# A change to a kernel

A Trainium2 kernel in raw Bass. Each change is traced through the code before it is run; then its result is given, and at the end why.

## The inputs

From the reference program:

~~~python
D_MODEL = 1024
BATCH = 1
SEQ = 256
DEPTH = 2
MEM_LEN = 256
A_HEADS = 4
A_HEAD_DIM = 64
A_WIDTH = A_HEADS * A_HEAD_DIM
CHUNK = 128
MLA_HEADS = 8
MLA_NOPE = 64
MLA_ROPE = 32
MLA_V = 64
Q_LORA = 256
KV_LORA = 128
MLA_WIDTH = MLA_HEADS * MLA_V
Q_BLOCK = 128
ROPE_BASE = 10000.0
C_WIDTH = 256
CONV_W = 3
D_WIDTH = 256
POOL_WINDOWS = (2, 4, 8, 16)
D_GROUP = D_WIDTH // len(POOL_WINDOWS)
MIX_WIDTH = A_WIDTH + MLA_WIDTH + C_WIDTH + D_WIDTH
P_A = 2 * A_WIDTH
P_B = Q_LORA + KV_LORA + MLA_ROPE
P_C = 3 * C_WIDTH
P_D = D_WIDTH
P_IN = P_A + P_B + P_C + P_D
X_HEADS = 4
X_HEAD_DIM = D_MODEL // X_HEADS
N_EXPERTS = 16
N_GROUPS = 4
EXPERTS_PER_GROUP = N_EXPERTS // N_GROUPS
TOP_K = 2
D_FF_EXPERT = 256
ALPHA = (2 * DEPTH) ** 0.25
BETA = (8 * DEPTH) ** -0.25
EPS = 1e-6
kernel_name = "hybrid_headgroup_deepnorm_moe_trunk"
~~~

The reference program's inputs, by name, type and shape:

~~~text
x: float32 [1, 256, 1024]
mem: float32 [1, 256, 1024]
positions: int32 [1, 256]
w_in: float32 [2, 1024, 1952]
gmlp_v_norm_g: float32 [2, 256]
gmlp_w_s: float32 [2, 4, 128, 128]
gmlp_b_s: float32 [2, 4, 128]
mla_q_norm_g: float32 [2, 256]
mla_w_uq: float32 [2, 256, 768]
mla_kv_norm_g: float32 [2, 128]
mla_w_ukv: float32 [2, 128, 1024]
conv_w: float32 [2, 3, 256]
pool_w: float32 [2, 4, 64, 64]
pool_scale: float32 [2, 256]
w_out: float32 [2, 1280, 1024]
ln1_g: float32 [2, 1024]
ln1_b: float32 [2, 1024]
xattn_wq: float32 [2, 1024, 1024]
xattn_wk: float32 [2, 1024, 1024]
xattn_wv: float32 [2, 1024, 1024]
xattn_wo: float32 [2, 1024, 1024]
ln2_g: float32 [2, 1024]
ln2_b: float32 [2, 1024]
router_w: float32 [1024, 16]
router_b: float32 [16]
moe_w_gate: float32 [2, 16, 1024, 256]
moe_w_up: float32 [2, 16, 1024, 256]
moe_w_down: float32 [2, 16, 256, 1024]
ln3_g: float32 [2, 1024]
ln3_b: float32 [2, 1024]
~~~

## The kernel

This version passes the check below. Parts that the changes do not touch are left out, as marked.

~~~python
from contextlib import ExitStack
import numpy as np
import concourse.bass as bass
from concourse import mybir
F32 = mybir.dt.float32
F32R = mybir.dt.float32r
BF16 = mybir.dt.bfloat16
I32 = mybir.dt.int32
ALU = mybir.AluOpType
ACT = mybir.ActivationFunctionType
AX_X = mybir.AxisListType.X
P = 128
# ... lines 13 to 21 left out
EPS = 1e-6
# ... lines 23 to 32 left out
RAW_SLOTS = 6
SPLIT_SLOTS = 2
# ... lines 35 to 38 left out
U_OUT = U_K + K_EARLY
OUT_CHUNKS = [(6, 2), (0, 2), (8, 2), (2, 2), (4, 2)]
U_K_LATE = U_OUT + len(OUT_CHUNKS)
K_UNITS = [U_K, U_K + 1, U_K + 2, U_K_LATE]
U_V = U_K_LATE + 1
U_Q = U_V + 4
U_O = U_Q + 4
U_MOE = U_O + 4
# ... lines 47 to 53 left out
def ring_jobs():
# ... lines 55 to 69 left out
    jobs += [("xc0", "act"), ("xc1", "act"), ("rt0", "act"), ("xc2", "act"), ("xc3", "dve"), ("rt1", "act")]
    jobs += [(f"gb{i}", "act") for i in range(8)]
    return jobs
def hybrid_trunk_kernel(nc, x, mem, positions, w_in, gmlp_v_norm_g, gmlp_w_s, gmlp_b_s, mla_q_norm_g,
# ... lines 74 to 76 left out
    _, SEQ, D = x.shape
    DEPTH = w_in.shape[0]
    E = router_w.shape[1]
    T = SEQ // P
    DC = D // P
    MIX = w_out.shape[1]
    YC = MIX // P
    FF = moe_w_gate.shape[3]
    QL = mla_w_uq.shape[1]
    ALPHA = float((2 * DEPTH) ** 0.25)
    assert T == 2 and DC == 8 and YC == 10 and FF == 256 and E == 16 and QL == 256
    UNITS = U_MOE + 3 * E
    PAIRS = E // 2
    MOE = expert_units(E)
# ... lines 91 to 96 stand in the diff
    INDEX = {name: i for i, (name, _) in enumerate(JOBS)}
    unit_jobs = set(IN_UNITS) | {f"xk{i}" for i in range(4)} | {f"xq{i}" for i in range(4)}
    ACT_LAYER = sum(by == "act" for _, by in JOBS)
    DVE_LAYER = sum(by == "dve" for _, by in JOBS)
    MISC_LAYER = sum(n not in unit_jobs for n, _ in JOBS)
    PRO = 1
    def emptied(name, l):
        i = INDEX[name]
        by = JOBS[i][1]
        n = sum(b == by for _, b in JOBS[:i + 1])
        return (l * ACT_LAYER + n) if by == "act" else (l * DVE_LAYER + n + PRO)
    def misc_done(name, l):
        return l * MISC_LAYER + sum(n not in unit_jobs for n, _ in JOBS[:INDEX[name] + 1]) + PRO
    def used(u, l):
# ... lines 111 to 116 stand in the diff
    with ExitStack() as ctx:
        def sb(name, shape, dt=F32):
            return ctx.enter_context(nc.sbuf_tensor(name, shape, dt))
        def sem(name):
            return ctx.enter_context(nc.semaphore(name))
        raw = sb("raw", [P, RAW_SLOTS, 2048])
        W_HI = -(-nc.sbuf_base // 32) * 32
        w_hi = sb("w_hi", [P, SPLIT_SLOTS, 2048], F32R)
        w_lo = sb("w_lo", [P, SPLIT_SLOTS, 2048], F32R)
        w_raw = nc.alloc_sbuf_tensor_at("w_raw", [P, 2 * SPLIT_SLOTS, 2048], F32, offset=W_HI)
        X = sb("X", [P, T, D])
# ... lines 128 to 132 left out
        mem_kT = sb("mem_kT", [P, T * D])
        Y_HI = -(-nc.sbuf_base // 32) * 32
        y_hi = sb("y_hi", [P, YC, SEQ], F32R)
        y_lo = sb("y_lo", [P, YC, SEQ], F32R)
        ln_w = sb("ln_w", [P, 2, D])
# ... lines 138 to 164 left out
        bn = sb("bn", [P, T, 2, 6])
        mv = sb("mv", [P, T, 2])
        lv = sb("lv", [P, T])
        lr = sb("lr", [P, T])
        minus_mean = sb("minus_mean", [P, 1])
# ... lines 170 to 172 left out
        before = sb("before", [P, P])
# ... lines 174 to 181 left out
        def rounded(name, off, *shape):
            return nc.alloc_sbuf_tensor_at(name, [P, *shape], F32R, offset=ARENA + 4 * off)
# ... lines 184 to 215 left out
            return bass.AP(v.tensor, v.offset, [list(v.ap[0]), [KEY_AT[h + 1] - KEY_AT[h], n], [1, SEQ]])
        passed = at(0, D)
        mem_in = mem_kT[:].rearrange("p (t d) -> p t d", t=T)
# ... lines 219 to 224 stand in the diff
        xprobsT = at(8192, 2, 512)
        gbc = at(0, E, SEQ)
        m_th = at(4096, 512)
# ... lines 228 to 231 left out
        xn_hi = rounded("xn_hi", 0, T, DC, P)
        xn_lo = rounded("xn_lo", 2048, T, DC, P)
# ... lines 234 to 236 left out
        to_token = rounded("to_token", 6000, PAIRS, SEQ)
# ... lines 238 to 241 left out
        quad = ctx.enter_context(nc.psum_tensor("quad", [P, 4, 512], F32))
        def bank(name):
            return ring[:, INDEX[name] % 4, :]
        def to_slot(t):
            return (y_hi, y_lo)[t][:, 4:8, :].rearrange("p a b -> p (a b)")
        def gather_bank(q, r):
            return (quad if q else ring)[:, r, :]
# ... lines 249 to 254 left out
        def of_pair(e):
            return slice(EXPERT_SLOTS * (e % 2), EXPERT_SLOTS * (e % 2) + EXPERT_SLOTS)
# ... lines 257 to 260 left out
        split_done = sem("split_done")
        unit_used = sem("unit_used")
# ... lines 263 to 265 left out
        quad_free = sem("quad_free")
# ... lines 267 to 277 left out
        ln_full = sem("ln_full")
        ln_read = sem("ln_read")
        ln_var = sem("ln_var")
        ln_rstd = sem("ln_rstd")
        ln_sum = sem("ln_sum")
        ln_stats = sem("ln_stats")
        x_ready = sem("x_ready")
# ... lines 285 to 299 left out
        y_ready = sem("y_ready")
        mem_full = sem("mem_full")
        quad_ready = sem("quad_ready")
# ... lines 303 to 314 left out
        slot_gated = sem("slot_gated")
        to_token_done = sem("to_token_done")
        to_token_moved = sem("to_token_moved")
# ... lines 318 to 323 stand in the diff
        moe_done = sem("moe_done")
        moe_tanh = sem("moe_tanh")
# ... lines 326 to 330 left out
        def gate_unit(e):
            return U_MOE + MOE.index(("g", e))
        def up_unit(e):
            return U_MOE + MOE.index(("u", e))
        def down_unit(e):
            return U_MOE + MOE.index(("d", e))
        def slot_view(u):
            k = SLOT[u]
            if k < RAW_SLOTS:
                return raw[:, k, :]
            if k >= LENT:
                return mem_kT[:] if k == LENT else lent
# ... lines 343 to 349 stand in the diff
            return (dst[:, 1 % SPLIT_SLOTS, 0:DC * KV_COLS].rearrange("p (k n) -> p k n", k=DC),
                    raw[:, 1 % RAW_SLOTS, 0:DC * 160].rearrange("p (k n) -> p k n", k=DC))
        @block.sync
# ... lines 353 to 362 stand in the diff
                elif before_me:
                    sp.wait_ge(unit_used, used(before_me[-1], l))
                elif l:
                    sp.wait_ge(unit_used, used(USERS[SLOT[u]][-1], l - 1))
                sp.sem_inc(sp_passed, 1)
                n = int(np.prod(shape))
                dst = slot_view(u)[:, 0:n].rearrange("p (a b) -> p a b", a=shape[0])
                sp.dma_start(dst, src).then_inc(raw_full[SLOT[u]], 16)
            def by_columns(w, c0, n):
                return w[:, c0:c0 + n].rearrange("(p c) n -> p c n", c=DC)
            def expert(l, e, what, u):
                if what == "d":
                    load(u, l, moe_w_down[l, e].rearrange("(c p) n -> p c n", p=P), (2, D))
# ... lines 376 to 378 left out
            for t in range(T):
                sp.dma_start(X[:, t, :], x[0, t * P:(t + 1) * P, :]).then_inc(start_full, 16)
            for l in range(DEPTH):
# ... lines 382 to 387 left out
                for i, (c0, n) in enumerate(OUT_CHUNKS):
                    src = w_out[l, c0 * P:(c0 + n) * P, :].rearrange("(c p) n -> p c n", p=P)
                    load(U_OUT + i, l, src, (n, D))
                for i in range(K_EARLY, 4):
                    load(K_UNITS[i], l, by_columns(xattn_wk[l], 256 * i, 256), (DC, 256))
                for i in range(4):
                    load(U_V + i, l, xattn_wv[l].rearrange("(p c) n -> p c n", c=DC)[:, 2 * i:2 * i + 2, :], (2, D))
# ... lines 395 to 401 left out
            for t in range(T):
                sp.wait_ge(x_ready, T + 3 * T * DEPTH - T + t + 1)
                sp.dma_start(out[0, t * P:(t + 1) * P, :], X[:, t, :]).then_inc(stored, 16)
            sp.wait_ge(stored, 16 * T)
        SMALL_LAYER = 16 * 17
        @block.gpsimd
        def _(pool):
# ... lines 409 to 444 left out
            def load_lent(l):
                if l:
                    for k in (LENT + 1, LENT):
                        pool.wait_ge(unit_used, used(USERS[k][-1], l - 1))
# ... lines 449 to 453 left out
            for l in range(DEPTH):
                def load_ln(g, b, n):
                    if n:
# ... lines 457 to 468 stand in the diff
                                                ALU.pow).then_inc(ln_rstd, 1)
                load_ln(ln1_g[l], ln1_b[l], 3 * l)
# ... lines 471 to 473 left out
                                        channel_multiplier=1).then_inc(ws_masked, 1)
                pool.wait_ge(ms_ready, l + 1)
# ... lines 476 to 495 stand in the diff
                if a == 0:
                    act.wait_ge(raw_full[SLOT[u]], landed(u, l))
                    slot_free(u, l)
                s = slice(a * n // 2, (a + 1) * n // 2)
                nc.scalar.copy(unit_slot(u, 0, n)[:, s], raw[:, SLOT[u], s]).then_inc(hi_done, 1)
# ... lines 501 to 503 left out
            def hi_rotary(l):
                act.wait_ge(raw_full[1], landed(1, l))
                slot_free(1, l)
                h, r = kv_views(w_hi)
# ... lines 508 to 511 left out
            def move(name, l, dst, src, scale=1.0, unit=None):
                if unit is None:
                    act.wait_ge(misc_ready, misc_done(name, l))
                else:
                    act.wait_ge(unit_used, used(unit, l))
# ... lines 517 to 540 left out
            with nc.allow_non_contiguous_dma(reason="small vectors, one element a partition"):
                act.dma_start(pos_i.bitcast(I32), positions[0].partition_broadcast(P)).then_inc(pre_full, 16)
                act.dma_start(freq[:, 0:1], rope_freq.rearrange("(p a) -> p a", a=1)).then_inc(pre_full, 16)
# ... lines 544 to 550 stand in the diff
                act.drain().then_inc(ln_stats, 1)
            NORMAL = 2048
            size = {1: DC * 160}
            for l in range(DEPTH):
                def ahead(u):
                    hi(u + SPLIT_SLOTS, l, size.get(u + SPLIT_SLOTS, NORMAL))
# ... lines 557 to 579 left out
                for i in range(2):
                    act.wait_ge(misc_ready, misc_done(f"kn{i}", l))
                    nc.scalar.activation(keys_of(4 * i, slice(0, 64), 2), bank2(f"kn{i}")[0:64], ACT.Copy)
                    nc.scalar.activation(keys_of(4 * i + 2, slice(0, 64), 2), bank2(f"kn{i}")[64:P],
# ... lines 584 to 631 left out
                for t in range(T):
                    for a in range(2):
                        last = nc.scalar.copy(xv[:, t, 512 * a:512 * a + 512], quad[:, 2 * t + a, :])
                last.then_inc(values_moved, 1)
                def queries(i):
                    move(f"xq{i}", l, qT[:, 2 * i:2 * i + 2, :], bank2(f"xq{i}"), scale=256.0 ** -0.5, unit=U_Q + i)
# ... lines 638 to 649 left out
                ahead(U_Q)
                queries(1)
                ahead(U_Q + 1)
                x_exps(0)
                queries(2)
                ahead(U_Q + 2)
                x_exps(1)
                queries(3)
                ahead(U_Q + 3)
# ... lines 659 to 661 left out
                for h in range(X_HEADS):
                    if h + 1 < X_HEADS:
                        x_probs_t(h + 1)
# ... lines 665 to 671 stand in the diff
                def logits_exp(t):
                    act.wait_ge(misc_ready, misc_done(f"rt{t}", l))
                    nc.scalar.activation(rt[:, 1, t, :], bank(f"rt{t}")[:, 0:E], ACT.Exp, scale=-1.0).then_inc(act_emptied, 1)
                def rows_high(t):
# ... lines 676 to 681 stand in the diff
                rows_high(1)
                logits_exp(1)
                def layer_end():
                    if l + 1 < DEPTH:
                        hi(0, l + 1, NORMAL)
                    norm_stats(2, l)
# ... lines 688 to 690 left out
                def tanh(dst, src, e, n):
                    act.wait_ge(unit_used, used(gate_unit(e), l))
                    nc.scalar.activation(dst, src, ACT.Tanh, scale=0.5).then_inc(moe_tanh, n)
                act.wait_ge(fits_ready, l + 1)
                act.sem_inc(act_passed, 1)
                with act.If(act.value_load(fits[0:1, 0:1], min_val=0, max_val=1)):
                    act.sem_inc(act_emptied, 8)
# ... lines 698 to 707 left out
                    def out_high(j):
                        act.wait_ge(half_out, l * PAIRS + (j + 1))
                        for a in range(2):
                            if a:
                                act.wait_ge(unit_used, used(down_unit(2 * j + 1), l))
                            nc.scalar.copy(y_of(y_hi, j, a),
# ... lines 714 to 719 left out
                    for b in range(4):
                        last = nc.scalar.copy(to_token[:, 2 * b:2 * b + 2, :],
                                              quad[:, b, :].rearrange("p (a b) -> p a b", a=2))
                    last.then_inc(to_token_moved, 1)
# ... lines 724 to 732 left out
                with act.Else():
# ... lines 734 to 740 left out
                    act.sem_inc(gath_act, 8)
                    act.sem_inc(to_token_moved, 1)
                    act.sem_inc(turned_moved, PAIRS)
                    act.sem_inc(out_hi, 2 * PAIRS)
                    layer_end()
        @block.vector
        def _(dve):
            def lo_half(u, l, n, a):
                dve.wait_ge(hi_done, l * (2 * U_MOE) + (2 * u + a + 1))
# ... lines 750 to 752 left out
                if a == 1:
                    low.then_inc(split_done, 1)
# ... lines 755 to 757 left out
            def lo_rotary(l):
                dve.wait_ge(hi_done, l * (2 * U_MOE) + 4)
# ... lines 760 to 763 left out
                dve.drain().then_inc(split_done, 1)
            def x_low(name, l, n, halfway=None, x_hi=x_hi, x_lo=x_lo):
                for j in range(4):
# ... lines 767 to 771 left out
                    nc.vector.tensor_tensor(x_lo[s], bank(f"{name}{j}").rearrange("p (a b) -> p a b", a=4),
                                            x_hi[s].bitcast(F32), ALU.subtract).then_inc(dve_emptied, 1)
            def split_y(c, n, src):
                nc.vector.tensor_copy(y_hi[:, c:c + n, :], src)
                dve.drain()
                nc.vector.tensor_tensor(y_lo[:, c:c + n, :], src, y_hi[:, c:c + n, :].bitcast(F32),
                                        ALU.subtract).then_inc(y_ready, 1)
                dve.drain()
            def gelu_poly(z):
                nc.vector.tensor_tensor(gt, z, z, ALU.mult)
                dve.drain()
                nc.vector.tensor_scalar(gt, gt, GELU_CUBIC, 1.0, ALU.mult, ALU.add)
                dve.drain()
                nc.vector.tensor_tensor(gt, gt, z, ALU.mult).then_inc(gelu_arg, 1)
            def gelu_end(z, n, l):
                dve.wait_ge(gelu_tanh, l * 2 + (n + 1))
                nc.vector.scalar_tensor_tensor(z, th, 1.0, z, ALU.add, ALU.mult)
                dve.drain()
            def head_max(h, l):
# ... lines 791 to 795 left out
                nc.vector.tensor_tensor(diag, diag, mask, ALU.add)
# ... lines 797 to 800 left out
            def head_norm(h, l):
                dve.wait_ge(act_emptied, emptied(f"s{h}", l))
                nc.vector.reciprocal(srec[:, h, :], ssum[:, h, :])
                dve.drain()
                nc.vector.tensor_scalar(probs[:, h % 4, 0:128], probs[:, h % 4, 0:128], srec[:, h, 0:1], None, ALU.mult)
# ... lines 806 to 852 stand in the diff
            size = {1: DC * 160}
            for l in range(DEPTH):
                def split_pair(i):
                    dve.wait_ge(misc_ready, misc_done(f"pv{i}", l))
                    src = bank(f"pv{i}")[:, 0:SEQ]
                    nc.vector.tensor_copy(y_hi[:, 2 + i, :], src)
                    dve.drain()
                    nc.vector.tensor_tensor(y_lo[:, 2 + i, :], src, y_hi[:, 2 + i, :].bitcast(F32), ALU.subtract)
                    dve.drain().then_inc(dve_emptied, 1)
                    dve.drain().then_inc(y_ready, 1)
                def ahead(u):
                    lo(u + SPLIT_SLOTS, l, size.get(u + SPLIT_SLOTS, NORMAL))
                if l == 0:
# ... lines 866 to 876 left out
                    nc.vector.tensor_scalar(a1, a1, ROUND_MAGIC, None, ALU.add)
                    dve.drain()
                    nc.vector.tensor_scalar(a1, a1, ROUND_MAGIC, None, ALU.subtract)
                    dve.drain()
                    for part in (TURN_HI, TURN_MID, TURN_LO):
                        nc.vector.scalar_tensor_tensor(a0, a1, -part, a0, ALU.mult, ALU.add)
# ... lines 883 to 896 left out
                dve.wait_ge(unit_used, used(1, l))
# ... lines 898 to 919 left out
                nc.vector.tensor_scalar(ms[:, 0:2], bank("ssq")[:, 0:2], 1.0 / QL, EPS, ALU.mult,
                                        ALU.add).then_inc(dve_emptied, 1)
                dve.wait_ge(misc_ready, misc_done("ssk", l))
                nc.vector.tensor_scalar(ms[:, 2:4], bank("ssk")[:, 0:2], 1.0 / P, EPS, ALU.mult,
                                        ALU.add).then_inc(dve_emptied, 1)
# ... lines 925 to 1023 left out
                for k in range(1, CONV_W):
                    for c in range(2):
                        nc.vector.scalar_tensor_tensor(zc[:, c, :], chp[:, c, k:k + SEQ], cw[:, c, k:k + 1], zc[:, c, :],
                                                       ALU.mult, ALU.add)
# ... lines 1028 to 1043 left out
                split_y(8, 2, th)
                split_pair(2)
                ahead(U_OUT)
# ... lines 1047 to 1053 stand in the diff
                for i in range(2, 4):
                    ahead(U_V + i)
                def x_head_max(h):
# ... lines 1057 to 1067 left out
                ahead(U_Q)
                x_head_max(0)
                ahead(U_Q + 1)
                x_head_norm(0)
                x_head_max(1)
                ahead(U_Q + 2)
# ... lines 1074 to 1078 left out
                ahead(U_Q + 3)
                for h in range(X_HEADS):
                    dve.wait_ge(act_emptied, emptied(f"cpv{h}", l))
# ... lines 1082 to 1088 stand in the diff
                    dve.wait_ge(xn_hi_done, l * T + t + 1)
                    nc.vector.tensor_tensor(xn_lo[:, t, chunks, :],
                                            X[:, t, :].rearrange("p (q c) -> p c q", c=DC)[:, chunks, :],
                                            xn_hi[:, t, chunks, :].bitcast(F32), ALU.subtract).then_inc(xn_lo_done, 1)
                rows_low(0, slice(0, DC))
                dve.wait_ge(act_emptied, emptied("rt1", l))
                score, sel, rank, weight, grp, member = (rt[:, i] for i in range(1, 7))
                nc.vector.tensor_scalar(score, score, 1.0, None, ALU.add)
# ... lines 1097 to 1100 left out
                nc.vector.tensor_tensor(sel, score, rbb, ALU.add)
# ... lines 1102 to 1104 left out
                def ranks(v, r, n):
# ... lines 1106 to 1114 left out
                    nc.vector.tensor_tensor(a, a, b, ALU.add)
                    dve.drain()
                    nc.vector.tensor_reduce(r, a, AX_X, ALU.add)
# ... lines 1118 to 1144 left out
                nc.vector.scalar_tensor_tensor(halves[:, :, 2:4], of_pairs, 0.5, halves[:, :, 0:2].bitcast(F32), ALU.mult,
                                               ALU.subtract)
# ... lines 1147 to 1149 left out
                nc.vector.scalar_tensor_tensor(place[:].rearrange("p t e -> p (t e)"),
                                               member.rearrange("p t e -> p (t e)"), -float(P), counts[:, 0:T * E],
                                               ALU.mult, ALU.add)
# ... lines 1153 to 1162 left out
                rows_low(1, slice(0, DC // 2))
                rows_low(1, slice(DC // 2, DC))
                nc.vector.tensor_scalar(fits[:], grp[:, 0, 12:13], float(EXPERT_SLOTS), None, ALU.is_le)
                dve.drain().then_inc(fits_ready, 1)
                for q in range(1, E // PER_GROUP):
                    one_hot(q)
# ... lines 1169 to 1175 stand in the diff
                with dve.If(dve.value_load(fits[0:1, 0:1], min_val=0, max_val=1)):
                    def gather_move(q):
                        for r in (1, 3):
# ... lines 1179 to 1181 left out
                    def hidden(j):
                        t = s_t[:, j % 2, :]
                        dve.wait_ge(moe_tanh, l * E + 2 * (j + 1))
                        nc.vector.scalar_tensor_tensor(t, s_th[:, j % 2, :], 1.0, ring[:, 0, 0:FF], ALU.add,
                                                       ALU.mult).then_inc(gate_read, 2)
                        dve.drain()
                        dve.wait_ge(unit_used, used(up_unit(2 * j + 1), l))
                        nc.vector.scalar_tensor_tensor(t, t, slot_gates[:, j:j + 1], ring[:, 1, 0:FF], ALU.mult,
                                                       ALU.mult).then_inc(h_ready, 2)
                    def out_low(j):
                        for a in range(2):
                            dve.wait_ge(out_hi, l * 2 * PAIRS + (2 * j + a + 1))
                            last = nc.vector.tensor_tensor(y_of(y_lo, j, a),
                                                           out_bank(j, a).rearrange("p (a b) -> p a b", a=2),
                                                           y_of(y_hi, j, a).bitcast(F32), ALU.subtract)
                        last.then_inc(out_split, 1)
# ... lines 1198 to 1219 left out
                with dve.Else():
                    def hidden(e):
# ... lines 1222 to 1224 left out
                        nc.vector.scalar_tensor_tensor(t, m_th, 1.0, g, ALU.add, ALU.mult).then_inc(gate_read, 1)
                        dve.drain()
                        dve.wait_ge(unit_used, used(up_unit(e), l))
# ... lines 1228 to 1234 left out
                        if e >= 4:
                            dve.wait_ge(unit_used, used(down_unit(e - 4), l))
                        nc.vector.tensor_copy(y_hi[:, y, :], t2)
                        dve.drain()
                        nc.vector.tensor_tensor(y_lo[:, y, :], t2, y_hi[:, y, :].bitcast(F32),
                                                ALU.subtract).then_inc(h_ready, 1)
# ... lines 1241 to 1244 left out
                    dve.sem_inc(gath_dve, 8)
                    dve.sem_inc(out_split, PAIRS)
                    layer_end()
        @block.tensor
        def _(pe):
            mm = nc.tensor.matmul
            def free(name, l):
                i = INDEX[name]
                if i >= 4:
                    last, by = JOBS[i - 4]
                    pe.wait_ge(act_emptied if by == "act" else dve_emptied, emptied(last, l))
# ... lines 1256 to 1258 left out
            def three(out, a_hi, a_lo, b_hi, b_lo, first, last):
                mm(out, a_hi, b_hi, start=first, stop=False)
                mm(out, a_hi, b_lo, start=False, stop=False)
                return mm(out, a_lo, b_hi, start=False, stop=last)
            def unit_views(u, k, n):
                return (unit_slot(u, 0, k * n).rearrange("p (k n) -> p k n", k=k),
                        unit_slot(u, 1, k * n).rearrange("p (k n) -> p k n", k=k))
            def rows_out(out, u, cols, l, n=256, x_hi=x_hi, x_lo=x_lo):
                h, lw = unit_views(u, DC, n)
# ... lines 1268 to 1270 left out
            def project(name, u, l, *x_parts):
                pe.wait_ge(split_done, split(u, l))
# ... lines 1273 to 1275 left out
                r.then_inc(unit_used, 1)
            def into_quad(a_hi, a_lo, c0, n, u, l, first, last, values=False):
                pe.wait_ge(split_done, split(u, l))
                h, lw = unit_views(u, n, D)
                for t in range(T):
                    s = slice(t * P, (t + 1) * P)
                    for k in range(n):
                        for a in range(2):
                            r = three(quad[:, 2 * t + a, :], a_hi[:, c0 + k, s], a_lo[:, c0 + k, s],
                                      h[:, k, 512 * a:512 * a + 512], lw[:, k, 512 * a:512 * a + 512],
                                      first and k == 0, last and k == n - 1)
                    if last and t == 0 and not values:
                        r.then_inc(quad_ready, 1)
                r.then_inc(unit_used, 1)
            def keep_busy(name, l, n):
                o = free(name, l)
                for _ in range(n):
                    mm(o[:, 0:P], ident[:], ident[:], start=True, stop=True)
            def transpose_x(name, l, n, tiles=range(T)):
                for j in (2 * t + i for t in tiles for i in range(2)):
# ... lines 1296 to 1300 left out
                    else:
                        if n == 0 and j % 2 == 0:
                            keep_busy(f"{name}3", l, (12, 14)[t])
                        pe.wait_ge(x_ready, l * (3 * T) + (n * T + t + 1))
# ... lines 1305 to 1310 left out
            pe.sem_inc(misc_ready, PRO)
# ... lines 1312 to 1333 left out
            for l in range(DEPTH):
# ... lines 1335 to 1346 left out
                pe.wait_ge(split_done, split(1, l))
                o = free("ckv", l)
                rows_out(o[:, 0:SEQ], 1, lambda v: v[:, 0:P], l, n=KV_COLS)
                rows_out(o[:, SEQ:], 1, lambda v: v[:, KV_COLS - P:], l, n=KV_COLS).then_inc(unit_used, 1)
                pe.wait_ge(split_done, split(2, l))
                o = free("v", l)
                h, lw = unit_views(2, DC, 256)
# ... lines 1354 to 1358 left out
                r.then_inc(unit_used, 1)
# ... lines 1360 to 1444 left out
                pe.sem_inc(pe_passed, 1)
# ... lines 1446 to 1450 left out
                def out_unit(i, need):
                    c0, n = OUT_CHUNKS[i]
                    pe.wait_ge(y_ready, l * 11 + need)
# ... lines 1454 to 1464 left out
                pe.wait_ge(quad_free, l * (3 * T) + T)
# ... lines 1466 to 1487 left out
                def queries(i):
                    project(f"xq{i}", U_Q + i, l, xb_hi, xb_lo)
# ... lines 1490 to 1499 left out
                for h in range(X_HEADS):
# ... lines 1501 to 1504 left out
                    for c in range(2):
                        for m in range(2):
# ... lines 1507 to 1527 stand in the diff
                pe.wait_ge(dve_emptied, emptied("xc3", l))
                logits(1)
                keep_busy("gb1", l, 26)
# ... lines 1531 to 1539 left out
                keep_busy("gb1", l, 7)
                def gather(q):
                    pe.wait_ge(slots_ready, l * 4 + (q + 1))
                    for r in range(4):
                        for c in range(2):
                            o = gather_bank(q, r)[:, c * 2 * P:(c + 1) * 2 * P]
                            for t in range(T):
                                sl = to_slot(t)[:, 256 * q:256 * q + 256]
                                mm(o, xn_hi[:, t, 2 * r + c, :], sl, start=t == 0, stop=False)
                                last = mm(o, xn_lo[:, t, 2 * r + c, :], sl, start=False, stop=t == T - 1)
                        last.then_inc(gathered, 1)
                def gather_first():
                    one_hot = [to_slot(t)[:, 0:256] for t in range(T)]
                    def part(k, t, x_part, first=False, last=False):
                        o = gather_bank(0, k // 2)[:, (k % 2) * 2 * P:(k % 2 + 1) * 2 * P]
                        return mm(o, x_part[:, t, k, :], one_hot[t], start=first, stop=last)
                    def but_last(k):
                        part(k, 0, xn_hi, first=True)
                        part(k, 0, xn_lo)
                        part(k, 1, xn_hi)
# ... lines 1560 to 1563 left out
                    for h in range(2):
# ... lines 1565 to 1567 left out
                        for k in (4 * h + 1, 4 * h + 3):
                            but_last(k)
                            part(k, 1, xn_lo, last=True).then_inc(gathered, 1)
                pe.wait_ge(act_emptied, emptied("rt1", l))
                gather_first()
                pe.wait_ge(quad_free, l * (3 * T) + 2 * T)
                gather(1)
                pe.wait_ge(fits_ready, l + 1)
                pe.sem_inc(pe_passed, 1)
                with pe.If(pe.value_load(fits[0:1, 0:1], min_val=0, max_val=1)):
                    pe.sem_inc(misc_ready, 8)
# ... lines 1579 to 1594 left out
                    def pair_wait(units):
                        for u in units:
                            pe.wait_ge(raw_full[SLOT[u]], landed(u, l))
                        return [slot_view(u) for u in units]
                    def project_slots(j, b, unit):
# ... lines 1600 to 1605 left out
                        r.then_inc(unit_used, 2)
# ... lines 1607 to 1619 left out
                    def down(j):
# ... lines 1621 to 1632 left out
                        r.then_inc(unit_used, 2)
                    def scatter(j):
                        pe.wait_ge(out_split, l * PAIRS + (j + 1))
                        for t in range(T):
# ... lines 1637 to 1641 left out
                            if j == PAIRS - 1 and t == 0:
                                r.then_inc(quad_ready, 1)
# ... lines 1644 to 1670 left out
                    scatter(PAIRS - 1).then_inc(moe_done, 1)
                with pe.Else():
# ... lines 1673 to 1681 left out
                    def moe_in(b, u):
                        pe.wait_ge(raw_full[SLOT[u]], landed(u, l))
# ... lines 1684 to 1688 left out
                        r.then_inc(unit_used, 1)
                    def moe_down(e):
                        u = down_unit(e)
                        pe.wait_ge(h_ready, l * E + (e + 1))
                        pe.wait_ge(raw_full[SLOT[u]], landed(u, l))
                        w = slot_view(u).rearrange("p (c n) -> p c n", c=2)
                        for t in range(T):
# ... lines 1696 to 1702 left out
                            if e == E - 1 and t == 0:
                                r.then_inc(quad_ready, 1)
                        r.then_inc(unit_used, 1)
                    pe.wait_ge(act_emptied, emptied("gb7", l))
                    pe.wait_ge(quad_free, l * (3 * T) + 2 * T)
# ... lines 1708 to 1719 left out
                    pe.sem_inc(gathered, 8)
                    pe.sem_inc(slot_gated, 1)
                    pe.sem_inc(to_token_done, 1)
                    pe.sem_inc(turned, PAIRS)
                    pe.sem_inc(half_out, PAIRS)
                    pe.drain().then_inc(moe_done, 1)
# ... lines 1726 to 1757 left out
~~~

## The check

Each version is built for the chip and then run in the instruction-level simulator with its race detector on. The run must end, and the outputs must be finite and agree with the reference within bounds. A version can fail by a data race, a semaphore race, a deadlock, NaN or inf, wrong values, a read of memory that it has not written, or a refusal by the build. The simulator fills memory that was never written with NaN and refuses most reads of bytes that still belong to an earlier tile.

## Change 1, to the kernel above

~~~diff
--- before.py
+++ after.py
@@ -91,6 +91,7 @@
     LENT = RAW_SLOTS + 2 * SPLIT_SLOTS
     RING = LENT + 2
     SLOT = [u % RAW_SLOTS for u in range(U_MOE)] + [m % RING for m in range(3 * E)]
+    SPLIT_AT = [u % SPLIT_SLOTS for u in range(U_O + 2)] + [SPLIT_SLOTS, U_O % SPLIT_SLOTS]
     USERS = [[u for u in range(UNITS) if SLOT[u] == k] for k in range(RING)]
     JOBS = ring_jobs()
     assert len(JOBS) % 4 == 0, "the banks must come round with the layer"
@@ -111,6 +112,12 @@
         return l * UNITS + (u + 1)
     def split(u, l):
         return l * U_MOE + (u + 1)
+    BY_VECTOR = (1,)
+    def norms_of(l, i, chosen):
+        return l * len(chosen) + sum(j < i for j in chosen)
+    def var_made(l, i, t):
+        return 3 * l + i + norms_of(l, i, BY_VECTOR) + (t + 1)
+    BY_SCALAR = [i for i in range(3) if i not in BY_VECTOR]
     def landed(u, l):
         users = USERS[SLOT[u]]
         return 16 * (l * len(users) + users.index(u) + 1)
@@ -219,6 +226,8 @@
         xb_hi = rounded("xb_hi", 9216, DC, SEQ)
         xb_lo = rounded("xb_lo", 0, DC, SEQ)
         kT = mem_kT[:].rearrange("p (c n) -> p c n", c=DC)
+        wx_hi = rounded("wx_hi", 9216, 2048)
+        wx_lo = rounded("wx_lo", 0, 2048)
         xv = at(2048, T, D)
         qT = at(4096, DC, SEQ)
         xprobs = at(6144, 4, 512)
@@ -318,6 +327,7 @@
         turned = sem("turned")
         turned_moved = sem("turned_moved")
         gate_read = sem("gate_read")
+        half_ready = sem("half_ready")
         half_out = sem("half_out")
         out_hi = sem("out_hi")
         out_split = sem("out_split")
@@ -343,7 +353,9 @@
             k -= RAW_SLOTS
             return w_raw[:, k // 2 + SPLIT_SLOTS * (k % 2), :]
         def unit_slot(u, part, n):
-            return (w_hi, w_lo)[part][:, u % SPLIT_SLOTS, 0:n]
+            if SPLIT_AT[u] == SPLIT_SLOTS:
+                return (wx_hi, wx_lo)[part][:, 0:n]
+            return (w_hi, w_lo)[part][:, SPLIT_AT[u], 0:n]
         KV_COLS = 192
         KV_PIECES = ((slice(0, 160), slice(0, 160)), (slice(160, 176), slice(144, 160)), (slice(176, 192), slice(128, 144)))
         def kv_views(dst):
@@ -353,10 +365,12 @@
         def _(sp):
             def load(u, l, src, shape):
                 before_me = [v for v in USERS[SLOT[u]] if v < u]
-                if SLOT[u] >= LENT and not before_me:
+                if SLOT[u] > LENT and not before_me:
+                    sp.wait_ge(unit_used, used(U_O + 2, l))
+                elif SLOT[u] == LENT and not before_me:
                     sp.wait_ge(misc_ready, misc_done("cs3", l))
                 elif SLOT[u] >= RAW_SLOTS and not before_me:
-                    last = max(v for v in range(U_MOE) if v % SPLIT_SLOTS == (SLOT[u] - RAW_SLOTS) // 2)
+                    last = max(v for v in range(U_MOE) if SPLIT_AT[v] == (SLOT[u] - RAW_SLOTS) // 2)
                     sp.wait_ge(unit_used, used(last, l))
                 elif before_me and before_me[-1] < U_MOE:
                     sp.wait_ge(split_done, split(before_me[-1], l))
@@ -457,12 +471,12 @@
                         pool.wait_ge(ln_read, 2 * T * n)
                     pool.dma_start(ln_w[:, 0, :], g.partition_broadcast(P)).then_inc(ln_full, 16)
                     pool.dma_start(ln_w[:, 1, :], b.partition_broadcast(P)).then_inc(ln_full, 16)
-                def ln_power(n):
+                def ln_power(i):
                     for t in range(T):
-                        if t == 0:
-                            pool.wait_ge(ln_var, n + 1)
+                        if t == 0 or i in BY_VECTOR:
+                            pool.wait_ge(ln_var, var_made(l, i, t))
                         else:
-                            pool.wait_ge(ln_stats, n + 1)
+                            pool.wait_ge(ln_stats, norms_of(l, i, BY_SCALAR) + 1)
                             nc.gpsimd.tensor_scalar(lv[:, 1:2], about_mean[:], 1.0 / D, EPS, ALU.mult, ALU.add)
                             pool.drain()
                         nc.gpsimd.tensor_tensor(lr[:, t:t + 1], lv[:, t:t + 1], minus_half[:, 0:1],
@@ -476,20 +490,22 @@
                 nc.gpsimd.tensor_tensor(rs[:], ms[:], minus_half[:], ALU.pow).then_inc(rs_ready, 1)
                 pool.wait_ge(vms_ready, l + 1)
                 nc.gpsimd.tensor_tensor(vrs[:], vms[:], minus_half[:, 0:2], ALU.pow).then_inc(vrs_ready, 1)
-                ln_power(3 * l)
+                ln_power(0)
                 load_ln(ln2_g[l], ln2_b[l], 3 * l + 1)
-                ln_power(3 * l + 1)
+                ln_power(1)
                 load_ln(ln3_g[l], ln3_b[l], 3 * l + 2)
                 if l + 1 < DEPTH:
                     load_small(l + 1)
-                ln_power(3 * l + 2)
+                ln_power(2)
                 if l + 1 < DEPTH:
                     load_lent(l + 1)
         @block.scalar
         def _(act):
             def slot_free(u, l):
-                if u >= SPLIT_SLOTS:
-                    act.wait_ge(unit_used, used(u - SPLIT_SLOTS, l))
+                if SPLIT_AT[u] == SPLIT_SLOTS:
+                    act.wait_ge(unit_used, used(U_Q + 3, l))
+                elif u >= SPLIT_SLOTS:
+                    act.wait_ge(unit_used, used(max(v for v in range(u) if SPLIT_AT[v] == SPLIT_AT[u]), l))
                 elif l:
                     act.wait_ge(unit_used, used(max(USERS[RAW_SLOTS + 2 * u + i][-1] for i in range(2)), l - 1))
             def hi_half(u, l, n, a):
@@ -544,7 +560,7 @@
                 act.dma_start(freq[:, 1:2], rope_sign.rearrange("(p a) -> p a", a=1)).then_inc(pre_full, 16)
             act.dma_start(rw[:], router_w.rearrange("(p c) e -> p c e", c=DC)).then_inc(rw_full, 16)
             def norm_stats(n, l):
-                act.wait_ge(ln_sum, l * 3 + (n + 1))
+                act.wait_ge(ln_sum, norms_of(l, n, BY_SCALAR) + 1)
                 nc.scalar.activation(passed, X[:, 1, :], ACT.Copy, scale=-1.0 / D, accum_out=minus_mean[:])
                 act.drain()
                 nc.scalar.activation(passed, X[:, 1, :], ACT.Square, bias=minus_mean[:], accum_out=about_mean[:])
@@ -665,7 +681,6 @@
                     move(f"cpv{h}", l, qT[:, 2 * h:2 * h + 2, :], bank2(f"cpv{h}"))
                 ahead(U_O)
                 ahead(U_O + 1)
-                norm_stats(1, l)
                 def turned_x(j):
                     t, c = j // 2, 4 * (j % 2)
                     move(f"xc{j}", l, xT[:, c:c + 4, t * P:(t + 1) * P], bank(f"xc{j}").rearrange("p (a b) -> p a b", a=4))
@@ -676,6 +691,7 @@
                     nc.scalar.copy(xn_hi[:, t], X[:, t, :].rearrange("p (q c) -> p c q", c=DC)).then_inc(xn_hi_done, 1)
                 turned_x(0)
                 turned_x(1)
+                act.wait_ge(unit_used, used(U_O + 3, l))
                 rows_high(0)
                 logits_exp(0)
                 turned_x(2)
@@ -806,47 +822,71 @@
                 nc.vector.tensor_scalar(probs[:, h % 4, 128:384], probs[:, h % 4, 128:384], srec[:, h, 1:2], None,
                                         ALU.mult)
                 dve.drain().then_inc(probs_ready, 1)
-            def layer_norm(n, l, done, count, meanwhile=None):
-                def add(t):
-                    for a in range(2):
-                        s = slice(512 * a, 512 * a + 512)
-                        nc.vector.scalar_tensor_tensor(X[:, t, s], X[:, t, s], ALPHA, quad[:, 2 * t + a, :],
-                                                       ALU.mult, ALU.add)
-                    dve.drain().then_inc(quad_free, 1)
-                    if t:
-                        dve.sem_inc(ln_sum, 1)
-                def stats(t):
-                    for a in range(2):
-                        nc.vector.bn_stats(bn[:, t, a, :], X[:, t, 512 * a:512 * a + 512])
-                    dve.drain()
-                    nc.vector.bn_aggr(mv[:, t, :], bn[:, t].rearrange("p a b -> p (a b)"))
-                    dve.drain()
-                    nc.vector.tensor_scalar(lv[:, t:t + 1], mv[:, t, 1:2], EPS, None,
-                                            ALU.add).then_inc(ln_var, 1)
-                def affine(t):
-                    dve.wait_ge(ln_rstd, l * (3 * T) + (n * T + t + 1))
-                    mean, op = (minus_mean[:], ALU.add) if t else (mv[:, t, 0:1], ALU.subtract)
-                    nc.vector.scalar_tensor_tensor(X[:, t, :], X[:, t, :], mean, ln_w[:, 0, :],
-                                                   op, ALU.mult).then_inc(ln_read, 1)
-                    dve.drain()
-                    nc.vector.scalar_tensor_tensor(X[:, t, :], X[:, t, :], lr[:, t:t + 1], ln_w[:, 1, :],
-                                                   ALU.mult, ALU.add).then_inc(ln_read, 1)
-                    dve.drain().then_inc(x_ready, 1)
-                dve.wait_ge(quad_ready, l * 3 + (n + 1))
-                add(0)
-                if meanwhile is None:
-                    stats(0)
+            def norm_add(t, a):
+                s = slice(512 * a, 512 * a + 512)
+                nc.vector.scalar_tensor_tensor(X[:, t, s], X[:, t, s], ALPHA, quad[:, 2 * t + a, :], ALU.mult, ALU.add)
+            def norm_part(t, a):
+                nc.vector.bn_stats(bn[:, t, a, :], X[:, t, 512 * a:512 * a + 512])
+            def norm_var(t):
+                dve.drain()
+                nc.vector.bn_aggr(mv[:, t, :], bn[:, t].rearrange("p a b -> p (a b)"))
+                dve.drain()
+                nc.vector.tensor_scalar(lv[:, t:t + 1], mv[:, t, 1:2], EPS, None, ALU.add).then_inc(ln_var, 1)
+            def norm_added(t):
+                for a in range(2):
+                    norm_add(t, a)
+                dve.drain().then_inc(quad_free, 1)
+            def norm_stats(t):
+                for a in range(2):
+                    norm_part(t, a)
+                norm_var(t)
+            def norm_affine(n, l, t):
+                dve.wait_ge(ln_rstd, l * (3 * T) + (n * T + t + 1))
+                by_scalar = t == 1 and n in BY_SCALAR
+                mean, op = (minus_mean[:], ALU.add) if by_scalar else (mv[:, t, 0:1], ALU.subtract)
+                nc.vector.scalar_tensor_tensor(X[:, t, :], X[:, t, :], mean, ln_w[:, 0, :], op, ALU.mult).then_inc(ln_read, 1)
+                dve.drain()
+                nc.vector.scalar_tensor_tensor(X[:, t, :], X[:, t, :], lr[:, t:t + 1], ln_w[:, 1, :],
+                                               ALU.mult, ALU.add).then_inc(ln_read, 1)
+                dve.drain().then_inc(x_ready, 1)
+            def first_norm(l, done, count, splits):
+                dve.wait_ge(quad_ready, l * 3 + 1)
+                norm_added(0)
                 dve.wait_ge(done, count)
-                add(1)
-                if meanwhile:
-                    meanwhile[0]()
-                    stats(0)
-                    meanwhile[1]()
-                dve.wait_ge(ln_full, l * 96 + 32 * (n + 1))
-                affine(0)
-                if meanwhile:
-                    meanwhile[2]()
-                affine(1)
+                norm_added(1)
+                dve.sem_inc(ln_sum, 1)
+                splits[0]()
+                norm_stats(0)
+                splits[1]()
+                dve.wait_ge(ln_full, l * 96 + 32)
+                norm_affine(0, l, 0)
+                splits[2]()
+                norm_affine(0, l, 1)
+            def second_norm(l, done, count):
+                dve.wait_ge(quad_ready, l * 3 + 2)
+                norm_added(0)
+                norm_stats(0)
+                dve.wait_ge(ln_full, l * 96 + 64)
+                norm_affine(1, l, 0)
+                dve.wait_ge(half_ready, l + 1)
+                norm_add(1, 0)
+                norm_part(1, 0)
+                dve.wait_ge(done, count)
+                norm_add(1, 1)
+                dve.drain().then_inc(quad_free, 1)
+                norm_part(1, 1)
+                norm_var(1)
+                norm_affine(1, l, 1)
+            def third_norm(l, done, count):
+                dve.wait_ge(quad_ready, l * 3 + 3)
+                norm_added(0)
+                norm_stats(0)
+                dve.wait_ge(done, count)
+                norm_added(1)
+                dve.sem_inc(ln_sum, 1)
+                dve.wait_ge(ln_full, l * 96 + 96)
+                norm_affine(2, l, 0)
+                norm_affine(2, l, 1)
             dve.sem_inc(x_ready, T)
             dve.sem_inc(dve_emptied, PRO)
             NORMAL = 2048
@@ -1047,7 +1087,7 @@
                 split_pair(3)
                 for u in range(U_OUT + 1, U_K_LATE - 1):
                     ahead(u)
-                layer_norm(0, l, unit_used, used(U_K_LATE - 1, l),
+                first_norm(l, unit_used, used(U_K_LATE - 1, l),
                            (lambda: ahead(U_K_LATE - 1), lambda: ahead(U_K_LATE), lambda: ahead(U_V)))
                 ahead(U_V + 1)
                 x_low("xb", l, 2, None, xb_hi, xb_lo)
@@ -1082,7 +1122,7 @@
                     split_y(2 * h, 2, qT[:, 2 * h:2 * h + 2, :])
                 for i in range(2):
                     ahead(U_O + i)
-                layer_norm(1, l, unit_used, used(U_O + 3, l))
+                second_norm(l, unit_used, used(U_O + 3, l))
                 dve.wait_ge(misc_ready, misc_done("xc3", l))
                 nc.vector.tensor_copy(xT[:, 4:8, P:2 * P], bank("xc3").rearrange("p (a b) -> p a b", a=4)).then_inc(dve_emptied, 1)
                 def rows_low(t, chunks):
@@ -1169,7 +1209,7 @@
                 def layer_end():
                     if l + 1 < DEPTH:
                         lo_half(0, l + 1, NORMAL, 0)
-                    layer_norm(2, l, moe_done, l + 1)
+                    third_norm(l, moe_done, l + 1)
                     if l + 1 < DEPTH:
                         x_low("xa", l + 1, 0, lambda: lo_half(0, l + 1, NORMAL, 1))
                         lo_rotary(l + 1)
@@ -1507,21 +1547,41 @@
                             r = mm(o[:, c * SEQ:(c + 1) * SEQ], xv[:, m, 256 * h + 128 * c:256 * h + 128 * c + P],
                                    xprobsT[:, h % 2, 256 * m:256 * m + 256], start=m == 0, stop=m == 1)
                     r.then_inc(misc_ready, 1)
-                for i in range(4):
+                pe.wait_ge(y_ready, l * 11 + 8)
+                into_quad(y_hi, y_lo, 0, 2, U_O, l, True, False)
+                def x_out(i, k, t, a):
+                    s = slice(t * P, (t + 1) * P)
+                    c = slice(512 * a, 512 * a + 512)
+                    h, lw = unit_views(U_O + i, 2, D)
+                    return three(quad[:, 2 * t + a, :], y_hi[:, 2 * i + k, s], y_lo[:, 2 * i + k, s], h[:, k, c], lw[:, k, c],
+                                 False, i == 3 and k == 1)
+                for i in range(1, 4):
                     pe.wait_ge(y_ready, l * 11 + (8 + i))
-                    into_quad(y_hi, y_lo, 2 * i, 2, U_O + i, l, i == 0, i == 3)
+                    pe.wait_ge(split_done, split(U_O + i, l))
+                    for k in range(2):
+                        for a in range(2):
+                            r = x_out(i, k, 0, a)
+                r.then_inc(quad_ready, 1)
+                for i in range(1, 4):
+                    for k in range(2):
+                        r = x_out(i, k, 1, 0)
+                r.then_inc(half_ready, 1)
+                for i in range(1, 4):
+                    for k in range(2):
+                        r = x_out(i, k, 1, 1)
+                    r.then_inc(unit_used, 1)
                 def logits(t):
                     o = free(f"rt{t}", l)
                     for k in range(DC):
                         r = mm(o[:, 0:E], xT[:, k, t * P:(t + 1) * P], rw[:, k, :], start=k == 0, stop=k == DC - 1)
                     r.then_inc(misc_ready, 1)
-                keep_busy("xc2", l, 19)
                 transpose_x("xc", l, 2, (0,))
                 keep_busy("xc2", l, 4)
                 if l == 0:
                     pe.wait_ge(rw_full, 16)
                 pe.wait_ge(act_emptied, emptied("xc1", l))
                 logits(0)
+                keep_busy("xc2", l, 7)
                 transpose_x("xc", l, 2, (1,))
                 keep_busy("rt1", l, 3)
                 pe.wait_ge(act_emptied, emptied("xc2", l))
~~~

### Trace

1. The hunks, in order.
- `SPLIT_AT` is a new table of U_O+4 = U_MOE entries: parity up to U_O+1, value 2 for U_O+2, U_O%2 for U_O+3.
- `BY_VECTOR`, `norms_of`, `var_made` and `BY_SCALAR` are semaphore count helpers.
- `wx_hi` at 9216 and `wx_lo` at 0 alias xb_hi and xb_lo.
- `half_ready` is a new semaphore.
- `unit_slot` uses the table.
- SP `load` has a new wait for the slot above LENT and a new `last`.
- Pool `ln_power(i)` waits on new counts of ln_var and ln_stats.
- Scalar `slot_free` and the count in `norm_stats` change, `norm_stats(1, l)` is removed, and a wait on U_O+3 precedes rows_high(0).
- Vector `layer_norm` is split into first_norm, second_norm and third_norm.
- PE output projection is reordered by token tile and column half, and the keep_busy calls move.

2. Units and slots. K_UNITS has three early units, so U_MOE = U_O+4, and the table length fits `range(U_MOE)`. With p = U_O%2: U_O is in p, U_O+1 in 1-p, U_O+2 in wx, U_O+3 in p. `slot_free(U_O+3)` takes the largest earlier v in p, which is U_O. `slot_free(U_O+1)` gives U_Q+3. `slot_free(U_O)` gives U_Q+2, as before. The MoE loads into w_raw wait on U_O+3 for pair p and on U_O+1 for pair 1-p. Index k//2 + 2*(k%2) puts raw slots 6 and 7 on split slot 0, and 8 and 9 on slot 1. These agree.

3. Does wx overwrite live bytes? xb_hi and xb_lo are read by `project(f"xq{i}", U_Q + i, l, xb_hi, xb_lo)`. Scalar waits `used(U_Q + 3, l)` before it writes wx_hi. Vector writes the low half after hi_done, which follows that wait. xv (2048 to 4096), qT (4096), xprobs (6144) and xprobsT (8192 to 9216) lie apart. `passed = at(0, D)` would overlap wx_lo, but the scalar norm that wrote it here is gone. xn_hi at 0 is written by rows_high(0), now behind `act.wait_ge(unit_used, used(U_O + 3, l))`. The definition of `lent` is left out. Its load waits used(U_O+2), which comes after the last read of wx_hi. The body of lo_half is partly unseen.

4. Can the PE order deadlock? Vector produces all four split_y results, then the low halves of U_O+2 and U_O+3. Scalar's hi(U_O+3) needs used(U_O). PE's `into_quad(y_hi, y_lo, 0, 2, U_O, l, True, False)` needs only y_ready 8 and split(U_O), both made earlier. It increments unit_used, so the chain moves. PE then waits split for U_O+1, U_O+2 and U_O+3 in order before any later unit_used. None of these splits needs used(U_O+1) or more, so there is no cycle.

5. Accumulation. For each of the four quad banks, U_O's k=0 starts the group and every x_out has first=False. Over i=1..3 and k=0,1 each bank gets six further products, and the last has stop at i=3, k=1. The t=0 pass covers a=0 and 1; the t=1 passes cover a=0, then a=1. All terms appear once. quad_ready rises once here, giving l*3+2 for the second norm. half_ready rises once a layer, matching l+1. unit_used rises three times in the last pass, in unit order.

6. PSUM banks. After quad_ready, Vector reads quad banks 0 and 1 while PE writes 2 and 3. After half_ready it reads bank 2 while PE writes 3. `dve.wait_ge(done, count)` with U_O+3 precedes the read of bank 3. The engines stay in different banks.

7. Norm counts. ln_var gets 1+2+1 = 4 a layer. var_made(l,0,0) = 4l+1, (l,1,0) = 4l+2, (l,1,1) = 4l+3, (l,2,0) = 4l+4, which matches. ln_stats and ln_sum get 2 a layer, and the waits are 2l+1 for norm 0 and 2l+2 for norm 2. ln_rstd still gets 6 a layer. In the second norm Pool makes t=0 after the first ln_var, so Vector's norm_affine(1, l, 0) can finish before norm_var(1) exists.

8. lv and lr sharing. Pool last touched lv[:,1] in norm 0 before ln_rstd, which Vector awaited. Vector's new write of lv[:,1] follows. Pool overwrites it in norm 2 after its own read. lr is rewritten only after load_ln's ln_read wait. mv[:,1] is used as the mean because n=1 is not in BY_SCALAR, and bn_aggr writes it before the read, with the ln_rstd round trip between.

9. Neighbours inside the vector norms. first_norm: norm_added(1) ends in a drain, then ln_sum rises, then stats(0) reads X[:,0], drained earlier. third_norm: each norm_added drains before stats or ln_sum. second_norm, tile 0: norm_added(0) drains, and norm_stats(0) follows. Those are ordered.

10. second_norm, tile 1. The lines are:
`norm_add(1, 0)`
`norm_part(1, 0)`
The first issues `scalar_tensor_tensor(X[:, 1, 0:512], ...)`, a write of X[:,1,0:512]. The next vector instruction is `bn_stats(bn[:, 1, 0, :], X[:, 1, 0:512])`, which reads exactly those bytes. Is there a drain or wait between? norm_add has none, norm_part has none at its head, and second_norm places none between the calls. The removed `add(t)` had `dve.drain().then_inc(quad_free, 1)` before stats. The first drain now comes only after norm_add(1, 1), behind the read.

11. Does queue order cover this? The Trainium skill's VectorE page says the hardware flush between vector operations does not make a same-engine read-after-write safe; a consumer directly behind its producer was measured reading the writer's tail stale. On that page an intervening instruction or a semaphore is among what removes the measured stale read, and here the pair is adjacent, with neither of them and no explicit drain between. Every other dependent pair printed in full on this engine has a drain, for instance inside norm_affine and between bn_stats and bn_aggr in norm_var. The pair therefore has no ordering at all, in both layers.

12. The other half. norm_add(1,1), drain, norm_part(1,1), then norm_var's drain before bn_aggr: ordered. The keep_busy moves use the bank of xc2 through `free` before its transposes, which is harmless.

13. Weighing. Table, counts, PE order and aliasing close on printed lines, apart from the unseen lo_half and `lent`. The undrained read of X[:,1,0:512] right behind its write is present on every schedule, and a race detector should report it first. Wrong values are second. The forecast is a data race.

Verdict before the run: it fails with a data race (chance of passing: 10 in 100).

### Result

The version failed with a data race.

~~~text
RaceCondition: Single-core race (core 0)
READ(X) without proper synchronization with prior op WRITE(X) which is DVE instruction #262, but this READ is only synchronized with DVE instructions through #261.
Prior Instruction I-2196 : DVE TensorScalarPtr wait:S[half_ready]>=1 out=[dt.float32@X_set+1024:[[2048, 128], [1, 512]]] in=[dt.float32@X_set+1024:[[2048, 128], [1, 512]], 1.4142135623730951, dt.float32@quad_set+1024:[[2048, 128], [1, 512]]] op0=AluOpType.mult reverse0=False op1=AluOpType.add reverse1=False apply_transpose=False is_tensor_scalar_addr=False is_scalar_tensor_tensor=True is_tensor_tensor_scan=False negate_second_output=False 
Current Instruction I-2197 : DVE BNStats out=[dt.float32@bn_set+12:[[24, 128], [1, 6]]] in=[dt.float32@X_set+1024:[[2048, 128], [1, 512]]] 
~~~

## Trying a fix

Step 10 found this fault. DVE instruction #262, I-2196, is `norm_add(1, 0)`: it waits for half_ready and writes X+1024, 512 wide. I-2197 is the `bn_stats` of `norm_part(1, 0)`, covered only through #261. A drain between the two calls in `second_norm` is what is missing.

~~~diff
--- before.py
+++ after.py
@@ -871,4 +871,5 @@
                 dve.wait_ge(half_ready, l + 1)
                 norm_add(1, 0)
+                dve.drain()
                 norm_part(1, 0)
                 dve.wait_ge(done, count)
~~~

The drain completes the write of X[:,1,0:512] before `bn_stats` reads it, in both layers. It changes no count and uses no space. The second half of tile 1 already has a drain between its write and its read. What remains is a fault that the first one hid: the loads above LENT, the reuse of lv, lr and mv by the second norm, or the aliasing of wx_hi and wx_lo, whose neighbours are partly left out. The printed lines order these, so a pass is likely. Chance of passing: 83 in 100.

The patched version passed the check.

The pass confirms that the drain between the two calls cures the fault. The count-free drain adds only the order that the read needs, and the work on the first half of tile 1 still starts ahead of the wait for U_O+3. The forecast's "The printed lines order these" goes too far: the definition of `lent` is left out, and so is part of the body of `lo_half`. The patched version was not run on a chip.

## Why change 1 failed

The deciding rule comes from the Trainium skill's VectorE page and from the message: the automatic flush after a Vector op does not make a same-engine read-after-write safe. Before the change, the drain in `add(t)` stood ahead of every `stats(t)`.

A chip may get wrong statistics too, but this pair was not run there: the copy that was measured read only the tail of its producer's tile, while `bn_stats` starts at the head of the 512 columns.

The trace in hindsight. The forecast was right, and by the real cause. Steps 10 and 11 decided it.

One inference is false, in step 2: "K_UNITS has three early units, so U_MOE = U_O+4". The equality is true but comes from the printed `U_MOE = U_O + 4`; K_UNITS plays no part in it. The recounted table is U_O+2 entries plus two, which is U_O+4.

The patched version's pass supports the closings on the split table, the `wx_hi`/`wx_lo` aliasing, the PE order and the norm counts, for the simulator only. Step 3 rested partly on left-out lines, the body of `lo_half` and the definition of `lent`. No second fault showed.

To carry over. When a Vector step is split into halves so that work on one half starts earlier, check that each half's write has its own drain or wait before the next Vector instruction reads it, since the old drain may now come after the first read.
